# Final layer norm: finer statistics and earlier transposes for the last two prompt tiles, and one sample multiply moved between engines

A Trainium2 kernel in raw Bass, reviewed for correctness before it was run.

## The reference

~~~python
import math
import jax, jax.numpy as jnp
from jax import lax
import numpy as np
D_MODEL = 1024
BATCH = 1
SEQ = 512
DEPTH = 1
DEC_BATCH = 8
DEC_SEQ = 4
PAST_LEN = 256
PAGE_SIZE = 128
HEAD_DIM = 64
H_A = 6
H_B = 6
C_GROUPS = 4
C_GROUP_DIM = 64
W_A = H_A * HEAD_DIM
W_B = H_B * HEAD_DIM
W_C = C_GROUPS * C_GROUP_DIM
MIX_WIDTH = W_A + W_B + W_C
IN_WIDTH = 3 * W_A + 3 * W_B + 2 * W_C
MOBA_BLOCK = 256
MOBA_TOPK = 3
MOBA_QBLOCK = 64
SB_QBLOCK = 128
CHUNK = 128
D_FF = 4 * D_MODEL
DEEPNORM_ALPHA = (2 * DEPTH) ** 0.25
DEEPNORM_BETA = (8 * DEPTH) ** -0.25
LN_EPS = 1e-5
kernel_name = 'hymba_moba_stickbreak_gmlp_deepnorm_step'
def layer_norm(x, g, b):
    xf = x.astype(jnp.float32)
    mu = xf.mean(-1, keepdims=True)
    var = jnp.square(xf - mu).mean(-1, keepdims=True)
    return ((xf - mu) * lax.rsqrt(var + LN_EPS) * g + b).astype(x.dtype)
def alibi_slopes(n):
    def pow2(m):
        start = 2.0 ** (-8.0 / m)
        return [start ** (i + 1) for i in range(m)]
    p = 2 ** int(math.floor(math.log2(n)))
    s = pow2(p)
    if p < n:
        s = s + pow2(2 * p)[0::2][: n - p]
    return jnp.asarray(np.array(s, dtype=np.float32))
def moba_attention(q, k, v, q_pos, slopes, q_block):
    Bn, H, Q, D = q.shape
    L = k.shape[2]
    n_blk = -(-L // MOBA_BLOCK)
    pad = n_blk * MOBA_BLOCK - L
    k = jnp.pad(k, ((0, 0), (0, 0), (0, pad), (0, 0)))
    v = jnp.pad(v, ((0, 0), (0, 0), (0, pad), (0, 0)))
    kb = k.reshape(Bn, H, n_blk, MOBA_BLOCK, D)
    vb = v.reshape(Bn, H, n_blk, MOBA_BLOCK, D)
    k_mean = kb.astype(jnp.float32).mean(3)
    k_sel = min(MOBA_TOPK, n_blk)
    scale = HEAD_DIM ** -0.5
    blk_ids = jnp.arange(n_blk)
    offs = jnp.arange(MOBA_BLOCK)
    bi = jnp.arange(Bn)[:, None, None]
    hi = jnp.arange(H)[None, :, None]
    def attend(args):
        qc, pc = args
        qb = pc.shape[0]
        cur = pc // MOBA_BLOCK
        gate = jnp.einsum('bhqd,bhnd->bhqn', qc.astype(jnp.float32), k_mean)
        gate = jnp.where(blk_ids[None, :] < cur[:, None], gate, -jnp.inf)
        _, top = lax.top_k(gate, k_sel)
        sel_ok = top < cur[:, None]
        cur_b = jnp.broadcast_to(cur[:, None], (Bn, H, qb, 1))
        blocks = jnp.concatenate([top, cur_b], -1)
        ok = jnp.concatenate([sel_ok, jnp.ones(cur_b.shape, bool)], -1)
        ns = blocks.shape[-1]
        flat = blocks.reshape(Bn, H, qb * ns)
        kg = kb[bi, hi, flat].reshape(Bn, H, qb, ns, MOBA_BLOCK, D)
        vg = vb[bi, hi, flat].reshape(Bn, H, qb, ns, MOBA_BLOCK, D)
        kpos = blocks[..., None] * MOBA_BLOCK + offs
        s = jnp.einsum('bhqd,bhqnsd->bhqns', qc, kg).astype(jnp.float32) * scale
        dist = (pc[:, None, None] - kpos).astype(jnp.float32)
        s = s - slopes[:, None, None, None] * dist
        mask = ok[..., None] & (kpos <= pc[:, None, None])
        s = jnp.where(mask, s, -jnp.inf)
        p = jax.nn.softmax(s.reshape(Bn, H, qb, ns * MOBA_BLOCK), axis=-1)
        p = p.reshape(Bn, H, qb, ns, MOBA_BLOCK).astype(v.dtype)
        return jnp.einsum('bhqns,bhqnsd->bhqd', p, vg)
    nq = Q // q_block
    qs = q.reshape(Bn, H, nq, q_block, D).transpose(2, 0, 1, 3, 4)
    ps = q_pos.reshape(nq, q_block)
    out = lax.map(attend, (qs, ps))
    return out.transpose(1, 2, 0, 3, 4).reshape(Bn, H, Q, D)
def stick_breaking_attention(q, k, v, q_pos, q_block):
    Bn, H, Q, D = q.shape
    L = k.shape[2]
    kpos = jnp.arange(L)
    scale = HEAD_DIM ** -0.5
    def attend(args):
        qc, pc = args
        z = jnp.einsum('bhqd,bhld->bhql', qc, k).astype(jnp.float32) * scale
        before = kpos[None, :] < pc[:, None]
        log_keep = jnp.where(before, jax.nn.log_sigmoid(-z), 0.0)
        after = lax.cumsum(log_keep, axis=3, reverse=True) - log_keep
        a = jnp.where(before, jnp.exp(jax.nn.log_sigmoid(z) + after), 0.0)
        return jnp.einsum('bhql,bhld->bhqd', a.astype(v.dtype), v)
    nq = Q // q_block
    qs = q.reshape(Bn, H, nq, q_block, D).transpose(2, 0, 1, 3, 4)
    ps = q_pos.reshape(nq, q_block)
    out = lax.map(attend, (qs, ps))
    return out.transpose(1, 2, 0, 3, 4).reshape(Bn, H, Q, D)
def chunk_spatial_gating(u, v, w_s, b_s):
    Bn, T, G, gd = v.shape
    n = min(T, CHUNK)
    w = jnp.tril(w_s[:, :n, :n])
    vc = v.reshape(Bn, T // n, n, G, gd)
    mix = jnp.einsum('gts,bcsgd->bctgd', w, vc) + jnp.transpose(b_s[:, :n])[:, :, None]
    return u * mix.reshape(Bn, T, G, gd)
def gather_pages(cache_l, page_table):
    g = cache_l[page_table]
    return g.reshape(g.shape[0], g.shape[1] * g.shape[2], g.shape[3], g.shape[4])
def hybrid_layer(h, past, q_pos, moba_qb, sb_qb, slopes, w_in, w_out, w_s, b_s,
                 lnc_g, lnc_b, ln1_g, ln1_b, w_ff1, w_ff2, ln2_g, ln2_b):
    Bn, T, _ = h.shape
    z = h @ w_in
    sizes = (W_A, W_A, W_A, W_B, W_B, W_B, W_C, W_C)
    splits = [sum(sizes[: i + 1]) for i in range(len(sizes) - 1)]
    qa, ka, va, qb, kb, vb, uc, vc = jnp.split(z, splits, axis=-1)
    qa = qa.reshape(Bn, T, H_A, HEAD_DIM)
    ka = ka.reshape(Bn, T, H_A, HEAD_DIM)
    va = va.reshape(Bn, T, H_A, HEAD_DIM)
    qb = qb.reshape(Bn, T, H_B, HEAD_DIM)
    kb = kb.reshape(Bn, T, H_B, HEAD_DIM)
    vb = vb.reshape(Bn, T, H_B, HEAD_DIM)
    if past is None:
        fka, fva, fkb, fvb = ka, va, kb, vb
    else:
        pka, pva, pkb, pvb = past
        fka = jnp.concatenate([pka, ka], axis=1)
        fva = jnp.concatenate([pva, va], axis=1)
        fkb = jnp.concatenate([pkb, kb], axis=1)
        fvb = jnp.concatenate([pvb, vb], axis=1)
    bhld = lambda t: t.transpose(0, 2, 1, 3)
    o_a = moba_attention(bhld(qa), bhld(fka), bhld(fva), q_pos, slopes, moba_qb)
    o_b = stick_breaking_attention(bhld(qb), bhld(fkb), bhld(fvb), q_pos, sb_qb)
    uc = jax.nn.gelu(uc).reshape(Bn, T, C_GROUPS, C_GROUP_DIM)
    vc = layer_norm(jax.nn.gelu(vc).reshape(Bn, T, C_GROUPS, C_GROUP_DIM), lnc_g, lnc_b)
    o_c = chunk_spatial_gating(uc, vc, w_s, b_s)
    mixed = jnp.concatenate([
        o_a.transpose(0, 2, 1, 3).reshape(Bn, T, W_A),
        o_b.transpose(0, 2, 1, 3).reshape(Bn, T, W_B),
        o_c.reshape(Bn, T, W_C)], axis=-1)
    h = layer_norm(DEEPNORM_ALPHA * h + mixed @ w_out, ln1_g, ln1_b)
    f = jnp.square(jax.nn.relu(h @ w_ff1)) @ w_ff2
    h = layer_norm(DEEPNORM_ALPHA * h + f, ln2_g, ln2_b)
    return h, (ka, va, kb, vb, vc.reshape(Bn, T, W_C))
def setup_inputs(seed: int = 0) -> dict:
    key = jax.random.key(seed)
    ks = jax.random.split(key, 24)
    n_pages = PAST_LEN // PAGE_SIZE
    n_used = DEC_BATCH * n_pages
    n_pool = n_used + n_used // 4
    f32 = jnp.float32
    nrm = lambda k, shape, s: jax.random.normal(k, shape, f32) * s
    cshape = (DEPTH, n_pool, PAGE_SIZE, H_A, HEAD_DIM)
    cshape_b = (DEPTH, n_pool, PAGE_SIZE, H_B, HEAD_DIM)
    page_table = jax.random.permutation(ks[6], n_pool)[:n_used].astype(jnp.int32).reshape(DEC_BATCH, n_pages)
    w_in = nrm(ks[7], (DEPTH, D_MODEL, IN_WIDTH), D_MODEL ** -0.5)
    col = jnp.arange(IN_WIDTH)
    is_value = ((col >= 2 * W_A) & (col < 3 * W_A)) | ((col >= 3 * W_A + 2 * W_B) & (col < 3 * W_A + 3 * W_B))
    w_in = w_in * jnp.where(is_value, DEEPNORM_BETA, 1.0).astype(f32)
    return {
        'x_prompt': nrm(ks[0], (BATCH, SEQ, D_MODEL), 1.0),
        'x_sample': nrm(ks[1], (DEC_BATCH, DEC_SEQ, D_MODEL), 1.0),
        'cache_k_a': nrm(ks[2], cshape, 1.0),
        'cache_v_a': nrm(ks[3], cshape, 1.0),
        'cache_k_b': nrm(ks[4], cshape_b, 1.0),
        'cache_v_b': nrm(ks[5], cshape_b, 1.0),
        'page_table': page_table,
        'ln_in_g': 1.0 + nrm(ks[8], (D_MODEL,), 0.02),
        'ln_in_b': nrm(ks[9], (D_MODEL,), 0.02),
        'w_in': w_in,
        'w_out': nrm(ks[10], (DEPTH, MIX_WIDTH, D_MODEL), MIX_WIDTH ** -0.5 * DEEPNORM_BETA),
        'w_spatial': nrm(ks[11], (DEPTH, C_GROUPS, CHUNK, CHUNK), CHUNK ** -0.5),
        'b_spatial': 1.0 + nrm(ks[12], (DEPTH, C_GROUPS, CHUNK), 0.1),
        'ln_c_g': 1.0 + nrm(ks[13], (DEPTH, C_GROUPS, C_GROUP_DIM), 0.02),
        'ln_c_b': nrm(ks[14], (DEPTH, C_GROUPS, C_GROUP_DIM), 0.02),
        'ln1_g': 1.0 + nrm(ks[15], (DEPTH, D_MODEL), 0.02),
        'ln1_b': nrm(ks[16], (DEPTH, D_MODEL), 0.02),
        'w_ff1': nrm(ks[17], (DEPTH, D_MODEL, D_FF), D_MODEL ** -0.5 * DEEPNORM_BETA),
        'w_ff2': nrm(ks[18], (DEPTH, D_FF, D_MODEL), D_FF ** -0.5 * DEEPNORM_BETA),
        'ln2_g': 1.0 + nrm(ks[19], (DEPTH, D_MODEL), 0.02),
        'ln2_b': nrm(ks[20], (DEPTH, D_MODEL), 0.02),
    }
def reference(x_prompt, x_sample, cache_k_a, cache_v_a, cache_k_b, cache_v_b, page_table,
              ln_in_g, ln_in_b, w_in, w_out, w_spatial, b_spatial, ln_c_g, ln_c_b,
              ln1_g, ln1_b, w_ff1, w_ff2, ln2_g, ln2_b):
    slopes = alibi_slopes(H_A)
    hp = layer_norm(x_prompt, ln_in_g, ln_in_b)
    hs = layer_norm(x_sample, ln_in_g, ln_in_b)
    pos_p = jnp.arange(SEQ, dtype=jnp.int32)
    pos_s = PAST_LEN + jnp.arange(DEC_SEQ, dtype=jnp.int32)
    st_p = []
    st_s = []
    for l in range(DEPTH):
        params = (w_in[l], w_out[l], w_spatial[l], b_spatial[l], ln_c_g[l], ln_c_b[l],
                  ln1_g[l], ln1_b[l], w_ff1[l], w_ff2[l], ln2_g[l], ln2_b[l])
        hp, sp = hybrid_layer(hp, None, pos_p, min(MOBA_QBLOCK, SEQ), min(SB_QBLOCK, SEQ), slopes, *params)
        past = (gather_pages(cache_k_a[l], page_table), gather_pages(cache_v_a[l], page_table),
                gather_pages(cache_k_b[l], page_table), gather_pages(cache_v_b[l], page_table))
        hs, ss = hybrid_layer(hs, past, pos_s, 1, DEC_SEQ, slopes, *params)
        st_p.append(sp)
        st_s.append(ss)
    k_a_prompt = jnp.stack([s[0] for s in st_p])
    v_a_prompt = jnp.stack([s[1] for s in st_p])
    k_b_prompt = jnp.stack([s[2] for s in st_p])
    v_b_prompt = jnp.stack([s[3] for s in st_p])
    k_a_sample = jnp.stack([s[0] for s in st_s])
    v_a_sample = jnp.stack([s[1] for s in st_s])
    k_b_sample = jnp.stack([s[2] for s in st_s])
    v_b_sample = jnp.stack([s[3] for s in st_s])
    v_c_sample = jnp.stack([s[4] for s in st_s])
    return (hp, hs, k_a_prompt, v_a_prompt, k_b_prompt, v_b_prompt,
            k_a_sample, v_a_sample, k_b_sample, v_b_sample, v_c_sample)
_drawn_inputs = setup_inputs
def setup_inputs(seed=0):
    import zlib
    import numpy as np
    out = dict(_drawn_inputs(seed))
    spreads = {}
    factors = {'b_spatial': 2.86,
     'ln_c_b': 2.917,
     'ln1_g': 7.824,
     'ln1_b': 7.8,
     'ln2_g': 8.055,
     'ln2_b': 8.361}
    for name, (base, spread) in spreads.items():
        noise = np.random.default_rng([zlib.crc32(name.encode()), seed]).standard_normal(out[name].shape)
        drawn = base * np.exp(spread * noise) if base else spread * noise
        out[name] = __import__('jax').numpy.asarray(drawn.astype(out[name].dtype))
    for name, factor in factors.items():
        out[name] = (out[name] * factor).astype(out[name].dtype)
    return out
~~~

## The kernel before

This version passed the check below.

Parts that the change does not touch are left out, as marked.

~~~python
from contextlib import ExitStack
import numpy as np
from concourse import mybir
ALU = mybir.AluOpType
ACT = mybir.ActivationFunctionType
AX_X = mybir.AxisListType.X
F32 = mybir.dt.float32
F32R = mybir.dt.float32r
I32 = mybir.dt.int32
P = 128
D_MODEL = 1024
KT = D_MODEL // P
SEQ = 512
NB = 8
NQ = 4
NS = NB * NQ
T = SEQ + NS
QT = SEQ // P
CUT = NS + 2 * P
WIDE = (T - CUT, CUT)
SAMPLES, PROMPT = slice(0, NS), slice(NS, T)
HD = 64
H = 6
PAIRS = H // 2
W_ATT = H * HD
GROUPS = 4
W_C = GROUPS * HD
PAST = 256
PAGE = 128
PAGES = PAST // PAGE
CHUNK = 128
D_FF = 4 * D_MODEL
SCALE = HD ** -0.5
ALPHA = 2 ** 0.25
EPS = 1e-5
MOBA_BLOCK = 256
MOBA_TOPK = 3
assert max(SEQ, PAST + NQ) <= 2 * MOBA_BLOCK and MOBA_TOPK >= 2
SLOPES = [0.25, 0.0625, 0.015625, 0.00390625, 0.5, 0.125]
NEG = -1e30
SK = PAST + NS
IN_UNITS = 22
OUT_UNITS = D_MODEL // P
FG = 4
NG = D_FF // (P * FG)
FF_UNITS = 2 * NG * FG
UNITS = IN_UNITS + OUT_UNITS + FF_UNITS
STAGE = 2
RING = 4
ITEMS = 2 * PAIRS * QT * 2
STRASSEN = 2
ROUNDS = NG - STRASSEN
PRODUCTS = 7
PART = KT * P // 2
PARTS = 2 * PRODUCTS + 2 * FG
W_AT = (8, 9, 10, 4, 5, 6, 7, 0, 1, 2, 3)
EVEN = T // 2
UP_BANKS = 6
K_RING = 8
K_EARLY = 2
K_SLOT = (*range(8), 2, 3, 4, 5, 6, 7, 2, 3)
V_IN_KEYS = {(1, 2): 0, (1, 3): 1, (3, 0): 0, (3, 1): 1, (3, 2): 4, (3, 3): 5}
X_ORDER = (QT, *range(QT))
C_TILE = (2, 3, 0, 1)
Y_ORDER = (0, 1, QT, 2, 3)
def tile_cols(t):
    return SAMPLES if t == QT else slice(NS + P * t, NS + P * (t + 1))
def _pack(*sizes):
    at, out = 0, {}
# ... lines 70 to 73 left out
CONST, CONSTS = _pack(("ident", P), ("below_neg", P), ("upto", P), ("mean", P))
S_CONST, S_CONSTS = _pack(("s_bias", 2 * SK), ("s_neg", 2 * SK), ("s_head", W_ATT),
                          ("s_pick", 16), ("s_chunk", NS))
S_ROWS = 4 * SK
def hybrid_layer(nc, x_prompt, x_sample, weights, cache_k_a, cache_v_a, cache_k_b, cache_v_b,
# ... lines 79 to 88 left out
    kv_sample = [[o.rearrange("l b t h d -> (l b t) (h d)") for o in kv]
                 for kv in ((k_a_sample, v_a_sample), (k_b_sample, v_b_sample))]
    rows = [P] * QT + [NS]
    with ExitStack() as ctx:
        def sb(name, shape, dt=F32, to=None):
            return (to or ctx).enter_context(nc.sbuf_tensor(name, shape, dt))
        def sem(name):
            return ctx.enter_context(nc.semaphore(name))
# ... lines 97 to 136 left out
        z_c = sb("z_c", [P, 4, T], to=after_x)
        k_new = [sb(f"k_new{y}", [P, PAIRS, NS], to=after_x) for y in range(2)]
        kv_new = [sb(f"kv_new{y}", [NS, 2, W_ATT], to=after_x) for y in range(2)]
        pr = ExitStack()
        k_tok1 = sb("k_tok1", [P, QT, P], to=pr)
# ... lines 142 to 166 left out
        v_s = sb("v_s", [P, 4, (QT + 1) * GROUPS], to=sa)
        wbd = sb("wbd", [NS, GROUPS, NS], to=sa)
        lnc_col = sb("lnc_col", [P, 2], to=sa)
        bsp = sb("bsp", [P, 2, CHUNK], to=sa)
# ... lines 171 to 179 left out
        after_x.close()
        ff = ExitStack()
        sd_c = sb("sd_c", [P, 2, 3], to=ff)
        rstd_c = sb("rstd_c", [P, 2, 3], to=ff)
        rstd_d = sb("rstd_d", [P, 2, 3, P], to=ff)
        norm1 = ExitStack()
        sq = sb("sq", [P, KT, CUT], to=norm1)
        r_sum = sb("r_sum", [P, T], to=norm1)
        sq_sum = sb("sq_sum", [P, T], to=norm1)
        norm1.close()
        t_sum0 = sb("t_sum0", [P, KT // 2, EVEN], to=ff)
        after_t = sb("after_t", [P, P], to=ff)
        w_raw2 = sb("w_raw2", [P, STAGE, KT * P], to=ff)
        head = ExitStack()
        relu = sb("relu", [P, FG, T], to=head)
        head.close()
        kept = sb("kept", [P, 2, 4, EVEN], to=ff)
        hid = sb("hid", [P, 2, T], to=ff)
        up = ExitStack()
        t_hi = sb("t_hi", [P, 3, KT // 2, EVEN], F32R, to=up)
        t_lo = sb("t_lo", [P, 3, KT // 2, EVEN], F32R, to=up)
        t_late = ExitStack()
        t_sum1 = sb("t_sum1", [P, KT // 2, EVEN], to=t_late)
        t_sum2 = sb("t_sum2", [P, KT // 2, EVEN], to=t_late)
        t_late.close()
        s_sum = sb("s_sum", [P, 4, PART], to=up)
        after_s = sb("after_s", [P, P], to=up)
        up.close()
        wo = ExitStack()
        wo_hi = sb("wo_hi", [P, OUT_UNITS - RING, KT * P], F32R, to=wo)
        wo_lo = sb("wo_lo", [P, OUT_UNITS - RING, KT * P], F32R, to=wo)
        wo.close()
        ln2 = sb("ln2", [P, 2, D_MODEL], to=ff)
        gb = sb("gb", [2, D_MODEL], to=ff)
        y_pair = sb("y_pair", [P, 2], to=ff)
        y_rows = sb("y_rows", [2, P], to=ff)
        y_n = sb("y_n", [P, QT + 1, D_MODEL], to=ff)
        y_st = sb("y_st", [P, QT + 1, 12], to=ff)
        y_mv = sb("y_mv", [P, QT + 1, 2], to=ff)
        y_sd = sb("y_sd", [P, QT + 1], to=ff)
        y_rs = sb("y_rs", [P, QT + 1], to=ff)
        y_sh = sb("y_sh", [P, QT + 1], to=ff)
        ff.close()
        acc = ctx.enter_context(nc.psum_tensor("acc", [P, 4, 512], F32))
        s_bank = [ctx.enter_context(nc.psum_tensor(f"s_bank{j}", [P, 512], F32)) for j in range(2)]
        t_bank = ctx.enter_context(nc.psum_tensor("t_bank", [P, 512], F32))
        o_bank = ctx.enter_context(nc.psum_tensor("o_bank", [P, 512], F32))
        def c_(name, r=P, lo=0, hi=None):
            where, t = (CONST, cst) if name in CONST else (S_CONST, s_cst)
            at, n = where[name]
            if t is s_cst and at < S_ROWS:
                t = s_rows
            elif t is s_cst:
                at -= S_ROWS
            return t[0:r, at + lo:at + (n if hi is None else hi)]
# ... lines 235 to 312 left out
        head_squared, head_hi_done = sem("head_squared"), sem("head_hi_done")
        ln2_loaded = sem("ln2_loaded")
        y_turned = sem("y_turned")
        y_stat, y_aggregated = [sem(f"y_stat{o}") for o in range(QT + 1)], sem("y_aggregated")
        y_std = sem("y_std")
        y_rec = sem("y_rec")
        y_copied = sem("y_copied")
        y_pool_done = sem("y_pool_done")
        y_dve_done = sem("y_dve_done")
        y_written = sem("y_written")
        def x_rows_sb(t):
            return xin[0:rows[t], t, :]
        def x_step(q):
            hf, k = 1 - q // KT, q % KT
# ... lines 327 to 331 left out
            return acc[:, (q + 2) % 4, 0:WIDE[OUT_ORDER[q][0]]]
        def item(n):
            i, s = divmod(n, 8)
            return i, s, s // 2, s % 2, P * (s // 2 + 1)
        OWN = (slice(0, HD), slice(HD, P))
        Q_PARTS = (slice(0, 2 * P), slice(2 * P, SEQ))
        def k_st(i):
            return (m_hi, m_lo)[i % 2][:, 6:8, PROMPT]
        def s_score_bank(gi):
            return t_bank if gi else s_bank[0]
        def pt_bank(n):
            return t_bank[:, :] if n % 2 == 0 else acc[:, 2, :]
        def y_banks(o):
            return ((s_bank[0][:, :], s_bank[1][:, :]), (t_bank[:, :], o_bank[:, :]),
                    (acc[:, 2, :], acc[:, 3, :]))[o % 3]
        def last_bank(q):
            return acc[:, q % (4 if q < KT else 2), 0:WIDE[1 - q // KT]]
        TURNS = [(0, 0), (1, 0), (0, 1), (1, 1), (2, 0), (2, 1), (3, 0), (4, 0), (3, 1), (4, 1)]
        def turned(o, j):
            return TURNS.index((o, j)) + 1
        def keys_of(n):
            slot = K_SLOT[n]
            return k_t0[:, slot] if slot < K_EARLY else k_t[:, slot - K_EARLY]
        def keys_sem(n):
            return kp_loaded[K_SLOT[n]], 16 * PAGES * (K_SLOT[:n].count(K_SLOT[n]) + 1)
        def values_of(gi, b4, pg):
            if (gi, b4) in V_IN_KEYS:
                return keys_of(V_IN_KEYS[gi, b4])[:, pg].rearrange("p c k -> p (c k)")
            if gi == 1:
                return w_raw[:, b4, W_ATT * pg:W_ATT * (pg + 1)]
            return v_pg[:, b4 - 1, pg, :] if b4 else v_pg0[:, pg, :]
        def values_sem(gi, b4):
            return vp_loaded[4 * (gi % 2) + b4], 16 * PAGES * (gi // 2 + 1)
        NORM_TILES = ((2, P), (3, CUT // 3))
        def norm_bank(hf):
# ... lines 367 to 370 left out
        MLP_HEAD = [("up", 0), ("up", 1), ("down", 0)]
        MLP_TAIL = [("last", NG - 1)]
        UPS, DOWNS = FG, KT
# ... lines 374 to 378 left out
        OUT_ORDER = [(0, m) for m in range(RING)] + [(1, 0)] + [(0, m) for m in range(RING, KT)] \
            + [(1, m) for m in range(1, KT)]
        ACT0, DVE0 = act_reads(FF0), dve_reads(FF0)
        DVE_END = DVE0 + STRASSEN * UPS + NG * 2 * DOWNS
        UP_PAIRS = 2 * ROUNDS
        LAST_PART = ROUNDS * PARTS
        ALL_PARTS = LAST_PART + 2 * FG
        STEPS = 2 * PRODUCTS + 2 * DOWNS
# ... lines 387 to 443 left out
        LEFT, RIGHT = slice(0, EVEN), slice(EVEN, T)
        @block.sync
        def _(sp):
# ... lines 447 to 562 left out
                    load_part(v)
            def load_part(v):
                sp.dma_start(raw_at(v), weights[FF0 + 3 * FG + v]).then_inc(raw_sem(v)[0], 16)
            mlp(sp, segment, rounds)
            sp.wait_ge(half_done, HALF0 + STEPS * (ROUNDS - 1) + 2 * PRODUCTS)
            for j, row in enumerate((ln2_g, ln2_b)):
                sp.dma_start(gb[j:j + 1, :], row).then_inc(gb_loaded, 16)
            for j, row in enumerate((ln2_g, ln2_b)):
                sp.dma_start(ln2[:, j, :], row.to_broadcast([P, D_MODEL])).then_inc(ln2_loaded, 16)
            def store(o, j, done, count):
                t = Y_ORDER[o]
                dst = y_prompt[0, P * t:P * (t + 1), :] if t < QT else y_sample.rearrange("b t d -> (b t) d")
                sp.wait_ge(done, count)
                sp.dma_start(dst[:, 512 * j:512 * (j + 1)],
                             y_n[0:rows[t], o, 512 * j:512 * (j + 1)]).then_inc(y_written, 16)
            for n in range(5):
                store(n // 2, (1, 0)[n % 2], y_pool_done, 2 * (n + 1))
            store(4, 0, y_dve_done, 3)
            store(2, 0, y_pool_done, 12)
            store(4, 1, y_dve_done, 4)
            sp.wait_ge(y_written, 16 * 2 * (QT + 1))
            for j in range(2):
                sp.wait_ge(kv_out[j], 16 * 6)
            sp.wait_ge(samples_written, 16 * 5)
        @block.gpsimd
        def _(pool):
            def lo_part(slot, stage, u):
                pool.wait_ge(hi_done, u - 1)
                for a in range(0, KT * P, 2 * P):
                    part = slice(a, a + 2 * P)
                    op = pool.tensor_tensor(w_lo[:, slot, part], w_raw[:, stage, part],
                                            w_hi[:, slot, part].bitcast(F32), ALU.subtract)
                op.then_inc(lo_done, 1)
            pool.memset(eps[:, :], EPS).then_inc(zeroed, 1)
            pool.memset(eps1[:, :], EPS / ALPHA ** 2).then_inc(eps1_set, 1)
            for y in range(2):
                pool.memset(qbd[y][:, :, :, :], 0.0).then_inc(zeroed, 1)
# ... lines 600 to 645 left out
            for g in range(GROUPS):
                pool.tensor_tensor(wbd[:, g, :], wbd[:, g, :], c_("s_chunk", NS), ALU.mult).then_inc(wsp_ready, 1)
            for u in range(IN_UNITS + RING, FF0):
                pool.wait_ge(hi_done, u - 1)
# ... lines 650 to 660 left out
                    hi, lo = part_at(i)
                    src, _ = part_from(i)
                    pool.wait_ge(part_hi, i + 1)
                    for a in range(0, PART, 2 * P):
                        cols = slice(a, a + 2 * P)
                        op = pool.tensor_tensor(lo[:, cols], src[:, cols], hi[:, cols].bitcast(F32), ALU.subtract)
                    op.then_inc(part_lo, 1)
            mlp(pool, segment, rounds)
            pool.wait_ge(ln2_loaded, 32)
            pool.wait_ge(part_lo, ALL_PARTS)
            for k in range(KT):
                cols = slice(P * k, P * (k + 1))
                pool.tensor_tensor(w_raw[:, 0, cols], ln2[:, 0, cols], c_("ident"), ALU.mult).then_inc(diag_ready, 1)
            for n in range(6):
                o, j = n // 2, (1, 0)[n % 2]
                r, cols = rows[Y_ORDER[o]], slice(512 * j, 512 * (j + 1))
                y = y_n[0:r, o, cols]
                pool.wait_ge(y_copied, n + 1)
                pool.tensor_tensor(y, y, ln2[0:r, 0, cols], ALU.mult).then_inc(y_pool_done, 1)
                pool.wait_ge(y_pool_done, 2 * n + 1)
                pool.tensor_tensor(y, y, ln2[0:r, 1, cols], ALU.add).then_inc(y_pool_done, 1)
            pool.wait_ge(y_pool_done, 12)
        @block.scalar
        def _(act):
            def hi_part(slot, stage, u, used, loaded):
                if used is not None:
                    act.wait_ge(half_done, used)
                act.wait_ge(w_loaded[stage], loaded)
                act.activation(w_hi[:, slot, :], w_raw[:, stage, :], ACT.Copy).then_inc(hi_done, 1)
            def hi_unit(u):
                hi_part(u % RING, u % STAGE, u, max(3, 2 * (u - RING + 1)), 16 * (u // STAGE + 1))
            act.wait_ge(zeroed, 1)
            act.activation(warm[:, :], eps[:, :], ACT.Sqrt)
            def x_std_step(o):
                t = X_ORDER[o]
                r = rows[t]
                act.wait_ge(x_stat, 3 * (o + 1))
                act.activation(x_sd[0:r, t:t + 1], x_mv[0:r, t, 1:2], ACT.Sqrt,
                               bias=eps[0:r, 0:1]).then_inc(x_std, 1)
            def x_normal(o, cols):
                t = X_ORDER[o]
                r = rows[t]
                act.wait_ge(x_factors, 2 * (o + 1))
                act.activation(xin[0:r, t, cols], xin[0:r, t, cols], ACT.Identity, bias=x_sh[0:r, t:t + 1],
# ... lines 705 to 763 left out
            def stack_q_hi(i, part):
# ... lines 765 to 769 left out
                for h in range(2):
                    src = z_q[i % 2][OWN[h], NS + cols.start:NS + cols.stop]
                    for order in range(2):
                        act.activation(q_st[OWN[h ^ order], h, order, cols], src, ACT.Copy).then_inc(q_stack_hi, 1)
# ... lines 774 to 864 left out
            def keep_s_probs(g):
                act.wait_ge(s_probs_turned, g + 1)
                act.activation(s_pt[:, 0:2, :], o_bank[:, 0:2 * P], ACT.Copy).then_inc(s_probs_copied, 1)
                act.activation(s_pt[0:NS, 2, :], o_bank[0:NS, 2 * P:3 * P], ACT.Copy).then_inc(s_probs_copied, 1)
            keep_s_probs(0)
            s_softmax(1)
# ... lines 871 to 877 left out
            for gi in range(1, 5):
# ... lines 879 to 882 left out
                if gi == 4:
                    act.wait_ge(v_sample, 2)
                    act.dma_start(v_c_sample.rearrange("l b t c -> (l b t) c"),
                                  vt[0:NS, QT, :]).then_inc(samples_written, 16)
                    act.wait_ge(kv_new_ready, 6)
                    for yy in range(2):
# ... lines 889 to 1035 left out
            for o in range(QT + 1):
                r = rows[Y_ORDER[o]]
                act.wait_ge(y_aggregated, o + 1)
                act.activation(y_sd[0:r, o:o + 1] if o != 3 else y_pair[:, 1:2], y_mv[0:r, o, 1:2], ACT.Sqrt,
                               bias=eps[0:r, 0:1]).then_inc(y_std, 1)
                if o >= 3:
                    continue
                act.wait_ge(y_rec, 2 * (o + 1))
                for j in (1, 0):
                    act.activation(y_n[0:r, o, 512 * j:512 * (j + 1)], y_banks(o)[j][0:r, :], ACT.Identity,
                                   bias=y_sh[0:r, o:o + 1], scale=y_rs[0:r, o:o + 1]).then_inc(y_copied, 1)
            act.wait_ge(y_rows_turned, 1)
            act.activation(y_rows[:, :], acc[0:2, 0, 0:P], ACT.Copy).then_inc(y_rows_copied, 1)
            act.wait_ge(y_rec, 7)
            for j in range(2):
                act.wait_ge(y_gained, j + 1)
                cols = slice(512 * j, 512 * (j + 1))
                act.activation(y_n[:, 3, cols], acc[:, 2 + j, :], ACT.Copy, scale=y_rs[:, 3:4]).then_inc(y_act_done, 1)
                act.wait_ge(y_act_done, j + 1)
                act.dma_start(y_prompt[0, P * Y_ORDER[3]:P * (Y_ORDER[3] + 1), cols],
                              y_n[:, 3, cols]).then_inc(y_written, 16)
        @block.vector
        def _(dve):
            def x_scale(o):
                t = X_ORDER[o]
                r = rows[t]
                dve.wait_ge(x_std, o + 1)
                dve.reciprocal(x_rs[0:r, t:t + 1], x_sd[0:r, t:t + 1]).then_inc(x_factors, 1)
# ... lines 1064 to 1066 left out
            def x_stats(o, j):
                t = X_ORDER[o]
                r = rows[t]
                dve.wait_ge(x_half_loaded[t] if t < 2 and j == 0 else x_loaded[t], 16)
                dve.bn_stats(x_st[0:r, t, 6 * j:6 * j + 6],
                             xin[0:r, t, 512 * j:512 * (j + 1)]).then_inc(x_stat, 1)
                if j:
                    dve.wait_ge(x_stat, 3 * o + 2)
                    dve.bn_aggr(x_mv[0:r, t, :], x_st[0:r, t, :]).then_inc(x_stat, 1)
            def x_value(q):
                hf, k, bank, other = x_step(q)
# ... lines 1078 to 1130 left out
            def stack_q_lo(i, part):
                cols = Q_PARTS[part]
                for h in range(2):
                    dve.wait_ge(q_stack_hi, 8 * i + 4 * part + 2 * h + 1)
                    z = z_q[i % 2][OWN[h], NS + cols.start:NS + cols.stop]
                    hi = q_st[OWN[h], h, 0, cols].bitcast(F32)
                    for order in range(2):
# ... lines 1138 to 1182 left out
            for n in range(ITEMS + 4):
# ... lines 1184 to 1190 left out
                if n < ITEMS and s == 2:
                    y, p = divmod(i, PAIRS)
                    dve.wait_ge(kv_turned, 3 * i + 3)
                    dve.tensor_copy(kv_new[y][:, :, P * p:P * (p + 1)],
                                    acc[0:NS, 3, 0:2 * P].rearrange("t (w c) -> t w c", w=2)).then_inc(kv_new_ready, 1)
                if i >= 1 and s == 3:
                    dve.wait_ge(mhi_ready, i)
# ... lines 1198 to 1240 left out
            dve.wait_ge(vt_zero, 1)
            dve.tensor_copy(vt[0:NS, QT, :], s_bank[1][0:NS, 2 * P:4 * P]).then_inc(vt_copied, 1)
            dve.wait_ge(vt_read, 1)
            dve.wait_ge(vt_copied, 2)
# ... lines 1245 to 1257 left out
            tmp = vsq[:, :, :].rearrange("p t c -> p (t c)")
            def mix(j, cols, src, at, parts, width):
                done = 2 * (j + (2 if at >= 2 * SEQ else 0))
                n = parts * width
                tj = tmp[:, at:at + n].rearrange("p (c t) -> p c t", t=width)
                row = bsp[:, j, 0:width].rearrange("p (o t) -> p o t", o=1).to_broadcast([P, parts, width])
                dve.scalar_tensor_tensor(tj, src.rearrange("p (c t) -> p c t", t=width), lnc_col[:, j:j + 1], row,
                                         ALU.mult, ALU.add).then_inc(mix_steps, 1)
# ... lines 1266 to 1271 left out
            for gi in range(1, 5):
# ... lines 1273 to 1297 left out
                if gi == 3:
                    dve.wait_ge(mix_ready, 3)
                    for j in range(2):
                        mix(j, SAMPLES, s_bank[1][:, 64 + NS * j:64 + NS * (j + 1)], 2 * SEQ + NS * j, NB, NQ)
                if gi == 3:
                    mix_rest(2, SAMPLES)
                    dve.wait_ge(lnc_loaded, 32)
                    own = vt[0:NS, QT, :]
                    dve.tensor_tensor(own, own, lnc[0:NS, 0, :], ALU.mult).then_inc(v_sample, 1)
                    dve.wait_ge(v_sample, 1)
                    dve.tensor_tensor(own, own, lnc[0:NS, 1, :], ALU.add).then_inc(v_sample, 1)
            def centre(hf, ks):
                dve.wait_ge(mean_ready, hf + 1)
# ... lines 1311 to 1372 left out
            dve.wait_ge(rstd_spread, 2)
            for k in range(KT + 2):
                if k < KT:
                    normed(1, k)
                if k >= 2:
                    h1_rest(1, k - 2)
            def up_tile(j, par, cols, sq_sem, sq_count, hi_sem, hi_count):
                dve.tensor_tensor(hid[:, j % 2, cols], relu[:, j, cols], relu[:, j, cols], ALU.mult).then_inc(sq_sem, 1)
                dve.wait_ge(sq_sem, sq_count)
                dve.tensor_copy(m_hi[:, FG * par + j, cols], hid[:, j % 2, cols]).then_inc(hi_sem, 1)
                dve.wait_ge(hi_sem, hi_count)
                return dve.tensor_tensor(m_lo[:, FG * par + j, cols], hid[:, j % 2, cols],
                                         m_hi[:, FG * par + j, cols].bitcast(F32), ALU.subtract)
            def norm2_stats(o, j):
                r = rows[Y_ORDER[o]]
                dve.wait_ge(y_turned, turned(o, j))
                dve.bn_stats(y_st[0:r, o, 6 * j:6 * j + 6], y_banks(o)[j][0:r, :]).then_inc(y_stat[o], 1)
            def norm2_aggregate(o):
                r = rows[Y_ORDER[o]]
                dve.wait_ge(y_stat[o], 2)
                dve.bn_aggr(y_mv[0:r, o, :], y_st[0:r, o, :]).then_inc(y_aggregated, 1)
            def norm2_scale(o):
                r = rows[Y_ORDER[o]]
                dve.wait_ge(y_std, o + 1)
                dve.reciprocal(y_rs[0:r, o:o + 1],
                               y_sd[0:r, o:o + 1] if o != 3 else y_pair[:, 1:2]).then_inc(y_rec, 1)
                if o < 3:
                    dve.wait_ge(y_rec, 2 * o + 1)
                    dve.scalar_tensor_tensor(y_sh[0:r, o:o + 1], y_mv[0:r, o, 0:1], -1.0, y_rs[0:r, o:o + 1],
                                             ALU.mult, ALU.mult).then_inc(y_rec, 1)
            def norm2_centre(o, j):
                cols = slice(512 * j, 512 * (j + 1))
                dve.scalar_tensor_tensor(y_n[:, o, cols], y_banks(o)[j], y_mv[:, o, 0:1], ln2[:, 0, cols],
                                         ALU.subtract, ALU.mult).then_inc(y_dve_done, 1)
            def norm2_finish(o, j, centred_count):
                cols = slice(512 * j, 512 * (j + 1))
                dve.wait_ge(y_dve_done, centred_count)
                dve.scalar_tensor_tensor(y_n[:, o, cols], y_n[:, o, cols], y_rs[:, o:o + 1], ln2[:, 1, cols],
                                         ALU.mult, ALU.add).then_inc(y_dve_done, 1)
            def segment(kind, par, prev, c):
                if kind == "up" and prev is None:
# ... lines 1414 to 1477 left out
                else:
                    for q in range(2 * DOWNS):
                        hf, m = 1 - q // DOWNS, q % DOWNS
                        if q in (DOWNS + 1, DOWNS + 2, DOWNS + 4):
                            norm2_scale((DOWNS + 1, DOWNS + 2, DOWNS + 4).index(q))
                        dve.wait_ge(half_done, c["tile"] * 2 + q + 1)
                        dve.tensor_tensor(res[:, m, halves(hf)], res[:, m, halves(hf)],
                                          last_bank(q), ALU.add).then_inc(acc_dve, 1)
                        if q in (DOWNS - 2, DOWNS - 1):
                            norm2_stats(q - DOWNS + 2, 0)
                        if q in (DOWNS, DOWNS + 1):
                            norm2_stats(q - DOWNS, 1)
                            norm2_aggregate(q - DOWNS)
                        if q in (DOWNS + 2, DOWNS + 3):
                            norm2_stats(2, q - DOWNS - 2)
                        if q == DOWNS + 3:
                            norm2_aggregate(2)
                        if q == DOWNS + 5:
                            norm2_stats(3, 0)
                            norm2_stats(4, 0)
            def up_rest(j, par):
                dve.wait_ge(hid_hi_done, FG + j + 1)
                dve.tensor_tensor(m_lo[:, FG * par + j, :], hid[:, j % 2, :], m_hi[:, FG * par + j, :].bitcast(F32),
                                  ALU.subtract).then_inc(hid_lo_done, 1)
            def t_add(out, one, other):
                dve.tensor_tensor(out[:, :, :], one, other, ALU.subtract).then_inc(t_summed, 1)
            def t_rest(n, src, hi, lo):
                dve.wait_ge(norm1_hi, 2 * KT + n + 1)
                dve.tensor_tensor(lo, src[:, :, :], hi.bitcast(F32), ALU.subtract).then_inc(norm1_lo, 1)
            def s_sums(n):
                t, p = divmod(n, 2)
                v = 2 * FG * t + 2 * p
                if n:
                    dve.wait_ge(part_lo, PARTS * ((n - 1) // 2) + PRODUCTS * ((n - 1) % 2) + 5)
                dve.wait_ge(*raw_sem(v))
                dve.wait_ge(*raw_sem(v + 1))
                a11, a12 = raw_at(v)[:, 0:PART], raw_at(v)[:, PART:2 * PART]
# ... lines 1515 to 1561 left out
                        dve.scalar_tensor_tensor(hid[:, 1, :], hid[:, 1, :], 0.0, hid[:, 1, :], ALU.max,
                                                 ALU.mult).then_inc(hid_squared, 1)
                    if t + 1 < ROUNDS:
                        s_sums(2 * t + 2)
                    for m in range(DOWNS):
                        for hf in range(2):
                            dve.wait_ge(half_done, HALF0 + STEPS * t + 2 * PRODUCTS + 2 * m + hf + 1)
                            dve.tensor_tensor(res[:, m, halves(hf)], res[:, m, halves(hf)],
                                              acc[:, 2 * (m % 2) + hf, 0:WIDE[hf]], ALU.add).then_inc(acc_dve, 1)
                        if m == 0 and t + 1 < ROUNDS:
                            s_more(2 * t + 2)
                        if m == 2:
                            hidden_rest(n)
                        if m == 4 and t + 1 < ROUNDS:
                            s_sums(2 * t + 3)
                            s_more(2 * t + 3)
            mlp(dve, segment, rounds)
            norm2_stats(3, 1)
            norm2_aggregate(3)
            dve.wait_ge(y_aggregated, 4)
            dve.tensor_scalar(y_pair[:, 0:1], y_mv[:, 3, 0:1], -1.0, None, ALU.mult).then_inc(y_mean_neg, 1)
            norm2_stats(4, 1)
            norm2_aggregate(4)
            norm2_scale(3)
            dve.wait_ge(ln2_loaded, 32)
            dve.wait_ge(y_aggregated, 5)
            norm2_centre(4, 0)
            norm2_scale(4)
            norm2_centre(4, 1)
            dve.wait_ge(y_rec, 8)
            norm2_finish(4, 0, 1)
            norm2_finish(4, 1, 2)
            dve.wait_ge(y_dve_done, 4)
        @block.tensor
        def _(pe):
            def spin(count, width=SEQ):
                zeros = qbd[0][:, :, :, :].rearrange("p b c q -> p (b c q)")
                for _ in range(count):
                    pe.matmul(acc[:, 0, 0:width], zeros[:, 0:P], zeros[:, 0:width], start=True, stop=True)
            def turn_x(q, t):
                hf, k, bank, _ = x_step(q)
                at = 0 if t == QT else NS + P * t if t < 2 else P * (t - 2)
                mm = pe.transpose(bank[:, at:at + rows[t]], xin[0:rows[t], t, P * k:P * (k + 1)], ident(rows[t]))
                if t in (1, 3):
                    mm.then_inc(xt_ready, 1)
            pe.wait_ge(zeroed, 2)
            spin(4)
            pe.wait_ge(const_loaded, 32)
            for o, t in enumerate((QT, 0, 1)):
                pe.wait_ge(x_norm, o + 1)
# ... lines 1612 to 1717 left out
            def turn_kv(i, s):
# ... lines 1719 to 1729 left out
                else:
                    for w in range(2):
                        mm = pe.transpose(acc[0:NS, 3, P * w:P * (w + 1)], src[:, w, SAMPLES], ident(P))
                mm.then_inc(kv_turned, 1)
            def s_scores(gi):
# ... lines 1735 to 1824 left out
            for ct in range(2):
                mm = pe.transpose(s_bank[1][0:NS, P * (2 + ct):P * (3 + ct)], z_c[:, 2 + ct, SAMPLES], ident(P))
            mm.then_inc(vt_ready, 1)
            def turn_s_probs(g):
# ... lines 1829 to 1834 left out
                pe.transpose(o_bank[:, P:2 * P], s_prob[:, P:2 * P], ident(P))
                pe.transpose(o_bank[0:NS, 2 * P:3 * P], s_prob[:, 2 * P:SK], ident(P)).then_inc(s_probs_turned, 1)
            def s_values(g):
                y = g // 2
# ... lines 1839 to 1841 left out
                for pg in range(PAGES + 1):
                    for b4 in range(4):
# ... lines 1844 to 1849 left out
                        else:
                            mm = pe.matmul(s_bank[0][r, 0:W_ATT], s_pt[0:NS, 2, r], kv_new[y][:, 1, :], start=False,
                                           stop=True, tile_position=(0, 32 * b4))
                mm.then_inc(s_values_done, 1)
# ... lines 1854 to 1872 left out
            def mix_samples():
                pe.wait_ge(s_lo_done, 3)
                pe.wait_ge(wsp_ready, 2 * GROUPS)
                for j in range(2):
                    for g2 in range(2):
                        g = 2 * j + g2
                        mm = pe.matmul(s_bank[1][HD * g2:HD * (g2 + 1), 64 + NS * j:64 + NS * (j + 1)],
                                       vt[0:NS, QT, HD * g:HD * (g + 1)], wbd[:, g, :], start=True, stop=True)
                mm.then_inc(mix_ready, 1)
            def offset_rows():
# ... lines 1883 to 2008 left out
            def segment(kind, par, prev, c):
# ... lines 2010 to 2048 left out
                            a, d = (0, 2 * (m - 1)) if m else (-first[0], -first[1])
                            pe.wait_ge(acc_act, c["act"] + a)
                            pe.wait_ge(acc_dve, c["dve"] + d)
                            both_halves((FF0 + j) % RING, lambda f: slice(2 * P * f + P * mj, 2 * P * f + P * (mj + 1)),
                                        m_hi, m_lo, [FG * par + f for f in range(FG)], 2 * (m % 2))
                else:
                    pe.wait_ge(hid_lo_done, (c["down"] + 1) * FG)
                    pe.wait_ge(up_kept, 2 * UP_PAIRS)
                    pe.wait_ge(up_added, 7 * UP_PAIRS)
                    for q in range(2 * DOWNS):
                        hf, m = 1 - q // DOWNS, q % DOWNS
                        if q < DOWNS and m % 2 == 0:
                            pe.wait_ge(part_lo, LAST_PART + m + 2)
                        if q <= KT:
                            pe.wait_ge(acc_dve, c["dve"] + (q - 3 if q >= 4 else 0 if q >= 2 else -2))
                        else:
                            pe.wait_ge(acc_dve, c["dve"] + q - 1)
                        down_part(LAST_PART + 2 * (m // 2), m % 2, par, last_bank(q), hf)
                        if q in (5, 6):
                            pe.wait_ge(acc_dve, c["dve"] + 4)
                            turn_stream(q - 5, 0)
                        if q == KT:
                            pe.wait_ge(acc_dve, c["dve"] + KT)
                            turn_stream(0, 1)
                            turn_stream(1, 1)
                        if q == KT + 1:
                            turn_stream(2, 0)
                            turn_stream(2, 1)
                        if q == KT + 5:
                            pe.wait_ge(acc_dve, c["dve"] + KT + 4)
                            pe.wait_ge(y_copied, 2)
                            turn_stream(3, 0)
                            pe.wait_ge(y_copied, 4)
                            turn_stream(4, 0)
            def turn_stream(o, j, ms=range(4)):
                t = Y_ORDER[o]
                for m in ms:
                    mm = pe.transpose(y_banks(o)[j][0:rows[t], P * m:P * (m + 1)],
                                      res[:, 4 * j + m, tile_cols(t)], ident(P))
                if ms[-1] == 3:
                    mm.then_inc(y_turned, 1)
            mlp(pe, segment, rounds)
            pe.wait_ge(acc_dve, DVE_END - 1)
            pe.wait_ge(diag_ready, KT)
            pe.wait_ge(y_copied, 6)
            for o in (3, 4):
                turn_stream(o, 1, range(3))
            pe.wait_ge(acc_dve, DVE_END)
            for o in (3, 4):
                turn_stream(o, 1, range(3, 4))
            for j in range(2):
                for m in range(4):
                    pe.matmul(acc[:, 2 + j, P * m:P * (m + 1)], res[:, 4 * j + m, tile_cols(Y_ORDER[3])],
                              w_raw[:, 0, P * (4 * j + m):P * (4 * j + m + 1)], start=(m == 0), stop=False)
            pe.wait_ge(y_mean_neg, 1)
            pe.wait_ge(y_std, 4)
            pe.transpose(acc[0:2, 0, 0:P], y_pair[:, :], ident(P)).then_inc(y_rows_turned, 1)
            pe.wait_ge(y_rows_copied, 1)
            pe.wait_ge(gb_loaded, 32)
            for j in range(2):
                pe.matmul(acc[:, 2 + j, :], y_rows[:, :], gb[:, 512 * j:512 * (j + 1)], start=False,
                          stop=True).then_inc(y_gained, 1)
def constants():
    c = np.zeros((P, CONSTS + SEQ), np.float32)
# ... lines 2113 to 2139 left out
    put("s_pick", (bb // NQ == b) & (bb % NQ == q) & (h < H))
    a, d = np.arange(NS)[:, None], np.arange(NS)[None, :]
    put("s_chunk", (a // NQ == d // NQ) & (a % NQ <= d % NQ))
    return c, s
def split_units(w_in, w_out, w_ff1, w_ff2):
# ... lines 2145 to 2154 left out
    def down(g):
        rows = w_ff2[P * FG * g:P * FG * (g + 1)]
        return [columns(rows, 2 * P * j, 2 * P) for j in range(FG)]
    units += up(0)
    for g in range(1, NG):
# ... lines 2160 to 2164 left out
_OUTS = [("y_prompt", (1, SEQ, D_MODEL)), ("y_sample", (NB, NQ, D_MODEL)),
# ... lines 2166 to 2170 left out
def kernel(x_prompt, x_sample, cache_k_a, cache_v_a, cache_k_b, cache_v_b, page_table, ln_in_g,
# ... lines 2172 to 2193 left out
    for name, v in arrays.items():
        arrays[name] = v = np.ascontiguousarray(v)
        args.append(nc.dram_tensor(name, v.shape, mybir.dt.from_np(v.dtype), kind="ExternalInput").ap())
    for name, shape in _OUTS:
        args.append(nc.dram_tensor(name, shape, F32, kind="ExternalOutput").ap())
# ... lines 2199 to 2202 left out
~~~

## The change

The change shortens the kernel's tail after the last down projection. The second half of streams 3 and 4 is turned in smaller pieces, the first piece before the last down product, and the vector engine takes their statistics over 256-column quarters as the pieces arrive, so only one quarter per stream is left at the end. The gain multiply for the first half of the sample rows moves from the pool engine to the vector engine. Semaphore counts and the statistics buffer are adjusted to match.

~~~diff
--- before.py
+++ after.py
@@ -213,9 +213,9 @@
         gb = sb("gb", [2, D_MODEL], to=ff)
         y_pair = sb("y_pair", [P, 2], to=ff)
         y_rows = sb("y_rows", [2, P], to=ff)
         y_n = sb("y_n", [P, QT + 1, D_MODEL], to=ff)
-        y_st = sb("y_st", [P, QT + 1, 12], to=ff)
+        y_st = sb("y_st", [P, QT + 1, 24], to=ff)
         y_mv = sb("y_mv", [P, QT + 1, 2], to=ff)
         y_sd = sb("y_sd", [P, QT + 1], to=ff)
         y_rs = sb("y_rs", [P, QT + 1], to=ff)
         y_sh = sb("y_sh", [P, QT + 1], to=ff)
@@ -345,9 +345,9 @@
             return ((s_bank[0][:, :], s_bank[1][:, :]), (t_bank[:, :], o_bank[:, :]),
                     (acc[:, 2, :], acc[:, 3, :]))[o % 3]
         def last_bank(q):
             return acc[:, q % (4 if q < KT else 2), 0:WIDE[1 - q // KT]]
-        TURNS = [(0, 0), (1, 0), (0, 1), (1, 1), (2, 0), (2, 1), (3, 0), (4, 0), (3, 1), (4, 1)]
+        TURNS = [(0, 0), (1, 0), (0, 1), (1, 1), (2, 0), (2, 1), (3, 0), (4, 0), (3, 2), (4, 2), (3, 3), (4, 3)]
         def turned(o, j):
             return TURNS.index((o, j)) + 1
         def keys_of(n):
             slot = K_SLOT[n]
@@ -576,11 +576,11 @@
                 sp.dma_start(dst[:, 512 * j:512 * (j + 1)],
                              y_n[0:rows[t], o, 512 * j:512 * (j + 1)]).then_inc(y_written, 16)
             for n in range(5):
                 store(n // 2, (1, 0)[n % 2], y_pool_done, 2 * (n + 1))
-            store(4, 0, y_dve_done, 3)
-            store(2, 0, y_pool_done, 12)
-            store(4, 1, y_dve_done, 4)
+            store(4, 0, y_dve_done, 4)
+            store(2, 0, y_pool_done, 11)
+            store(4, 1, y_dve_done, 5)
             sp.wait_ge(y_written, 16 * 2 * (QT + 1))
             for j in range(2):
                 sp.wait_ge(kv_out[j], 16 * 6)
             sp.wait_ge(samples_written, 16 * 5)
@@ -674,13 +674,16 @@
             for n in range(6):
                 o, j = n // 2, (1, 0)[n % 2]
                 r, cols = rows[Y_ORDER[o]], slice(512 * j, 512 * (j + 1))
                 y = y_n[0:r, o, cols]
-                pool.wait_ge(y_copied, n + 1)
-                pool.tensor_tensor(y, y, ln2[0:r, 0, cols], ALU.mult).then_inc(y_pool_done, 1)
-                pool.wait_ge(y_pool_done, 2 * n + 1)
+                if n < 5:
+                    pool.wait_ge(y_copied, n + 1)
+                    pool.tensor_tensor(y, y, ln2[0:r, 0, cols], ALU.mult).then_inc(y_pool_done, 1)
+                    pool.wait_ge(y_pool_done, 2 * n + 1)
+                else:
+                    pool.wait_ge(y_dve_done, 1)
                 pool.tensor_tensor(y, y, ln2[0:r, 1, cols], ALU.add).then_inc(y_pool_done, 1)
-            pool.wait_ge(y_pool_done, 12)
+            pool.wait_ge(y_pool_done, 11)
         @block.scalar
         def _(act):
             def hi_part(slot, stage, u, used, loaded):
                 if used is not None:
@@ -1386,12 +1389,17 @@
             def norm2_stats(o, j):
                 r = rows[Y_ORDER[o]]
                 dve.wait_ge(y_turned, turned(o, j))
                 dve.bn_stats(y_st[0:r, o, 6 * j:6 * j + 6], y_banks(o)[j][0:r, :]).then_inc(y_stat[o], 1)
+            def norm2_quarters(o, j, qs):
+                dve.wait_ge(y_turned, turned(o, j))
+                for q in qs:
+                    dve.bn_stats(y_st[:, o, 6 * q:6 * q + 6],
+                                 y_banks(o)[q // 2][:, 256 * (q % 2):256 * (q % 2 + 1)]).then_inc(y_stat[o], 1)
             def norm2_aggregate(o):
-                r = rows[Y_ORDER[o]]
-                dve.wait_ge(y_stat[o], 2)
-                dve.bn_aggr(y_mv[0:r, o, :], y_st[0:r, o, :]).then_inc(y_aggregated, 1)
+                r, parts = rows[Y_ORDER[o]], 2 if o < 3 else 4
+                dve.wait_ge(y_stat[o], parts)
+                dve.bn_aggr(y_mv[0:r, o, :], y_st[0:r, o, 0:6 * parts]).then_inc(y_aggregated, 1)
             def norm2_scale(o):
                 r = rows[Y_ORDER[o]]
                 dve.wait_ge(y_std, o + 1)
                 dve.reciprocal(y_rs[0:r, o:o + 1],
@@ -1492,10 +1500,17 @@
                             norm2_stats(2, q - DOWNS - 2)
                         if q == DOWNS + 3:
                             norm2_aggregate(2)
                         if q == DOWNS + 5:
-                            norm2_stats(3, 0)
-                            norm2_stats(4, 0)
+                            norm2_quarters(3, 0, range(2))
+                            norm2_quarters(4, 0, range(2))
+                            dve.wait_ge(ln2_loaded, 32)
+                            dve.wait_ge(y_copied, 6)
+                            dve.tensor_tensor(y_n[0:NS, 2, 0:512], y_n[0:NS, 2, 0:512], ln2[0:NS, 0, 0:512],
+                                              ALU.mult).then_inc(y_dve_done, 1)
+                        if q == DOWNS + 6:
+                            norm2_quarters(3, 2, range(2, 3))
+                            norm2_quarters(4, 2, range(2, 3))
             def up_rest(j, par):
                 dve.wait_ge(hid_hi_done, FG + j + 1)
                 dve.tensor_tensor(m_lo[:, FG * par + j, :], hid[:, j % 2, :], m_hi[:, FG * par + j, :].bitcast(F32),
                                   ALU.subtract).then_inc(hid_lo_done, 1)
@@ -1575,24 +1590,24 @@
                         if m == 4 and t + 1 < ROUNDS:
                             s_sums(2 * t + 3)
                             s_more(2 * t + 3)
             mlp(dve, segment, rounds)
-            norm2_stats(3, 1)
+            norm2_quarters(3, 3, range(3, 4))
             norm2_aggregate(3)
             dve.wait_ge(y_aggregated, 4)
             dve.tensor_scalar(y_pair[:, 0:1], y_mv[:, 3, 0:1], -1.0, None, ALU.mult).then_inc(y_mean_neg, 1)
-            norm2_stats(4, 1)
+            norm2_quarters(4, 3, range(3, 4))
             norm2_aggregate(4)
             norm2_scale(3)
             dve.wait_ge(ln2_loaded, 32)
             dve.wait_ge(y_aggregated, 5)
             norm2_centre(4, 0)
             norm2_scale(4)
             norm2_centre(4, 1)
             dve.wait_ge(y_rec, 8)
-            norm2_finish(4, 0, 1)
-            norm2_finish(4, 1, 2)
-            dve.wait_ge(y_dve_done, 4)
+            norm2_finish(4, 0, 2)
+            norm2_finish(4, 1, 3)
+            dve.wait_ge(y_dve_done, 5)
         @block.tensor
         def _(pe):
             def spin(count, width=SEQ):
                 zeros = qbd[0][:, :, :, :].rearrange("p b c q -> p (b c q)")
@@ -2062,8 +2077,12 @@
                         if q <= KT:
                             pe.wait_ge(acc_dve, c["dve"] + (q - 3 if q >= 4 else 0 if q >= 2 else -2))
                         else:
                             pe.wait_ge(acc_dve, c["dve"] + q - 1)
+                        if q == 2 * DOWNS - 1:
+                            pe.wait_ge(y_copied, 4)
+                            for o in (3, 4):
+                                turn_stream(o, 1, range(2))
                         down_part(LAST_PART + 2 * (m // 2), m % 2, par, last_bank(q), hf)
                         if q in (5, 6):
                             pe.wait_ge(acc_dve, c["dve"] + 4)
                             turn_stream(q - 5, 0)
@@ -2084,16 +2103,16 @@
                 t = Y_ORDER[o]
                 for m in ms:
                     mm = pe.transpose(y_banks(o)[j][0:rows[t], P * m:P * (m + 1)],
                                       res[:, 4 * j + m, tile_cols(t)], ident(P))
-                if ms[-1] == 3:
+                if ms[-1] in (1, 3):
                     mm.then_inc(y_turned, 1)
             mlp(pe, segment, rounds)
             pe.wait_ge(acc_dve, DVE_END - 1)
             pe.wait_ge(diag_ready, KT)
             pe.wait_ge(y_copied, 6)
             for o in (3, 4):
-                turn_stream(o, 1, range(3))
+                turn_stream(o, 1, range(2, 3))
             pe.wait_ge(acc_dve, DVE_END)
             for o in (3, 4):
                 turn_stream(o, 1, range(3, 4))
             for j in range(2):
~~~

## The check

The check is the build for the chip, then a run in the instruction-level simulator with its race detector on. The run must end, and the outputs must be finite and agree with the reference within bounds. The ways it can end:

A. it passes
B. a data race: two accesses to the same memory (SBUF, PSUM or DRAM) that nothing orders, a PSUM bank conflict among them
C. a semaphore race: a wait that different increments can meet, or an increment or clear that is not ordered with a wait and can change what the wait sees
D. deadlock or hang: instructions wait on each other for ever, whether the build finds the cycle, the simulator stops, or the run times out
E. NaN or inf turns up in an output or on the way
F. wrong values: finite, but they differ from the reference by more than the check allows
G. a read of memory that was never written or still holds another tile's data, or an access out of bounds
H. the build refuses the kernel: no space, an operand or instruction that the hardware rules do not allow, or a check of the builder such as low-precision accumulation
I. the chip stops the program with an error

## The review, before the run

**PSUM banks of streams 3 and 4 (least trusted).** `y_banks(3)[1]` is `s_bank[1]` and `y_banks(4)[1]` is `o_bank`, one 2 KiB bank each.

- At `q == 15` PE writes columns 0:256 of both banks with `turn_stream(o, 1, range(2))`, raising `y_turned` to 9 and 10.
- At `q == DOWNS + 6` DVE reads those columns with `norm2_quarters(3, 2, range(2, 3))` and the same call for stream 4.
- After the segment PE writes columns 256:384 of the same banks with `turn_stream(o, 1, range(2, 3))`.

That later write waits for `acc_dve` at `DVE_END - 1`, `diag_ready`, and `y_copied` 6. `DVE_END - 1` is `c["dve"] + 15`, the increment of the `q == 14` add. DVE issues that add before the two quarter reads, so the wait does not cover them. `y_copied` 6 is ACT's work on stream 2, and `diag_ready` is the pool's; neither depends on the reads.

Only the next wait, `acc_dve` at `DVE_END`, follows them in DVE order. It guards the `range(3, 4)` transposes, not the `range(2, 3)` ones.

The columns are disjoint, but the bank and quadrants are the same. The Trainium skill's PSUM page makes a TensorE write beside a VectorE read in one bank and quadrant a collision, even at different columns. The old code read each bank only after its fourth transpose, so it had no such pair.

The last `down_part` sits between the PE steps, so the two may well miss each other in time, but no semaphore orders them. Moving the `range(2, 3)` transposes behind `DVE_END`, or behind a count on the quarter reads, would close it.

**First use of those banks.** PE waits for `y_copied` 4 before the early transposes, so ACT has copied streams 0 and 1. Their statistics came earlier through `y_rec`. Safe.

**`res` at the early transposes.** They read `res` tiles 4 and 5, written at `q` 12 and 13. The `q == 15` wait is `c["dve"] + 14`, which covers both. Safe.

**`y_turned`.** Eight increments for the earlier turns, then 9 and 10, then 11 and 12. `range(2, 3)` ends in 2 and does not increment. This matches `TURNS`. Safe.

**`y_stat` and shapes.** Streams 3 and 4 get 2 + 1 + 1 = 4 increments, and `norm2_aggregate` waits for 4 and reads 24 values. Streams 0 to 2 still use 2 and 12. Quarters are equal in count, so the aggregate is right. Both late streams have 128 rows.

**`y_dve_done`.** The sample multiply makes 1, the centres 2 and 3, the finishes 4 and 5. Finish waits 2 and 3, stores 4 and 5, and the closing wait 5 all agree.

**`y_pool_done`.** Five pairs make 10 and the last add 11. `store(2, 0, y_pool_done, 11)` and the final wait agree. Each of these semaphores has one incrementing engine.

**Moved multiply.** DVE waits for `ln2_loaded` 32 and `y_copied` 6, the copy of stream 2 with `j = 0`. The pool waits for `y_dve_done` 1 before its add on the same columns. ACT, DVE, pool and store are chained.

**Deadlock.** DVE at `q == 13` waits for `y_turned` 8, issued by PE after its own `q == 13` product. PE needs only `c["dve"] + 12` and `y_copied` 4 there. `y_copied` 6 follows `norm2_scale(2)` at `q == 12`. At `q == 14` DVE waits for turns that need only the `q == 13` add. No cycle.

**Space.** `y_st` grows by 240 bytes per partition. From `ln2` onward the region is about 33.9 KB against 34,816 bytes for `up`, which shares the base. The shifted small tiles still lie over `s_sum`, as before.

**Numerics and uninitialised reads.** All 24 values are written before aggregation. No dtype changes.

Chances: A 0.29, B 0.62, C 0.02, D 0.02, E 0.01, F 0.01, G 0.01, H 0.01, I 0.01.

Forecast: B.

## The result

The version failed with a data race.

~~~text
PsumBankConflict: PSUM bank conflict (core 0): PE WRITE(s_bank1) and the earlier DVE READ(s_bank1) both use PSUM bank 5, partitions 0-31, and nothing orders them: the earlier instruction is DVE instruction #790 and engine PE is only synchronized with DVE instructions through #789. Two engines may not access one 2048-byte PSUM bank within the same 32-partition quadrant at the same time, reads included and whether or not their bytes overlap (here partitions 0-127 on DVE and 0-127 on PE): the bank is one single-ported RAM per partition and the hardware does not arbitrate. On trn2 the NEFF runs to completion and NRT reports TRAINIUM_NC_ERROR_TYPE_PSUM_COLLISION (NRT_EXEC_COMPLETED_WITH_ERR, code 1004), a colliding read can return corrupted data and a colliding Activation or DVE write is mostly dropped; measured for every pairing of a PE write, an Activation read or write and a DVE read or write in one block, clean across quadrants and across banks. Order the two with a semaphore wait, or put them on different banks. (neuron-cc's scheduler fences such pairs, in a pass concourse does not run; Tile serializes the accesses to each PSUM bank.)
Prior Instruction I-4516 : DVE BNStats wait:S[y_turned]>=9 out=[dt.float32@y_st_set+84:[[120, 128], [1, 6]]] in=[dt.float32@s_bank1_set:[[512, 128], [1, 256]]]  update:S[y_stat3]++1
Current Instruction I-10514 :  PE Matmult wait:S[y_copied]>=6 out=[dt.float32@s_bank1_set+256:[[512, 128], [1, 128]]] in=[dt.float32@cst_set:[[512, 128], [1, 128]], dt.float32@res_set+3552:[[4352, 128], [1, 128]]] start_tensor_calc=True stop_tensor_calc=True is_transpose=True tile_size=(128, 128) tile_position=(0, 0) 
~~~

## The repair

A later version passed the same check. Against the failing version:

~~~diff
--- before.py
+++ after.py
@@ -2105,18 +2105,19 @@
                     mm = pe.transpose(y_banks(o)[j][0:rows[t], P * m:P * (m + 1)],
                                       res[:, 4 * j + m, tile_cols(t)], ident(P))
                 if ms[-1] in (1, 3):
                     mm.then_inc(y_turned, 1)
             mlp(pe, segment, rounds)
             pe.wait_ge(acc_dve, DVE_END - 1)
             pe.wait_ge(diag_ready, KT)
             pe.wait_ge(y_copied, 6)
             for o in (3, 4):
+                pe.wait_ge(y_stat[o], 3)
                 turn_stream(o, 1, range(2, 3))
             pe.wait_ge(acc_dve, DVE_END)
             for o in (3, 4):
                 turn_stream(o, 1, range(3, 4))
             for j in range(2):
                 for m in range(4):
                     pe.matmul(acc[:, 2 + j, P * m:P * (m + 1)], res[:, 4 * j + m, tile_cols(Y_ORDER[3])],
                               w_raw[:, 0, P * (4 * j + m):P * (4 * j + m + 1)], start=(m == 0), stop=False)
             pe.wait_ge(y_mean_neg, 1)
~~~

## Why

The fault is a PSUM bank conflict between two steps that the change created by turning the second halves of streams 3 and 4 in three pieces.

For stream 3, `y_banks(3)[1]` is `s_bank[1]`. The three events on that bank that matter here are these.

1. PE, at `q == 2 * DOWNS - 1`, runs `turn_stream(o, 1, range(2))`. It writes columns 0:256 and raises `y_turned` to 9.
2. DVE, at `q == DOWNS + 6`, runs `norm2_quarters(3, 2, range(2, 3))`. It waits for `y_turned` 9 and reads columns 0:256.
3. PE, after `mlp(pe, segment, rounds)`, runs `turn_stream(o, 1, range(2, 3))` and writes columns 256:384.

Nothing orders step 3 after step 2. In front of step 3 stand `pe.wait_ge(acc_dve, DVE_END - 1)`, `pe.wait_ge(diag_ready, KT)` and `pe.wait_ge(y_copied, 6)`.

The first counts the `q == 14` add, which DVE issues immediately before the quarter read. The second is the pool's work. The third is ACT's copy of stream 2, which needs DVE only up to `norm2_scale(2)` at `q == 12`. The `DVE_END` wait would cover the read, but it comes after step 3.

The message fits this number by number. The prior instruction is a BNStats waiting for `S[y_turned]>=9` and writing `y_st_set+84`, which is 3 × 24 + 6 × 2: stream 3, quarter 2. The current one writes `s_bank1_set+256` from `res_set+3552`. With T = 544 that is 6 × 544 + 32 + 256: tile 6, prompt rows 256 to 383, so stream 3 with m = 2. PE is synchronized through DVE #789 and the read is #790, which agrees with the wait on the add.

The columns are disjoint, but bank and quadrants are the same, and the tool counts that as a conflict. The old code had no such pair: DVE read each bank only after its fourth transpose. The change put a read between the first and second pieces and left the second piece with the waits of the old `range(3)` loop.

Stream 4 repeats the pattern on `o_bank`. The message names only the `s_bank1` pair; by the same reading of the code the `o_bank` pair was unordered too.

The repair is one line, `pe.wait_ge(y_stat[o], 3)`, before each `range(2, 3)` transpose. `y_stat[3]` and `y_stat[4]` each rise to 2 with quarters 0 and 1, to 3 with quarter 2 and to 4 with quarter 3, all from DVE. Quarter 3 needs a `y_turned` that PE raises only later, so 3 means that quarter 2 has been read. The increment sits on the reading instruction itself, so this is a real order and not a silenced check. The index `o` matters: stream 4's read is issued after stream 3's, and a wait on `y_stat[3]` alone would not cover it.

The wait adds no cycle. Quarter 2 needs `y_turned` 9 and 10, which PE raises before reaching the wait. The repaired version passed the check.

Moving the `range(2, 3)` loop behind `DVE_END` should also work, though those transposes would then start later (not run). The evidence does not show whether the two accesses overlapped in time.

## On a chip

It can do harm on a chip if the two accesses overlap: the Trainium skill's PSUM page reports that a TensorE write beside a VectorE read in one bank and quadrant raises a collision error, with status 1004, and mostly returns wrong data to the reader, which here would spoil the statistics of the last norm. Whether the last down product keeps them apart in time is not shown, and nothing in the code guarantees it.

## The review in hindsight

The review was right, and its forecast of B named the pair the tool reported. What decided it was counting the wait: "`DVE_END - 1` is `c["dve"] + 15`, the increment of the `q == 14` add", followed by the observation that DVE issues that add before the quarter reads. It then checked that `y_copied` 6 and `diag_ready` do not reach the reads by another route, and that `DVE_END` comes one loop too late.

One real flaw is the weighting. It left 0.29 for A, with the remark that the two "may well miss each other in time". The check has a race detector on, and its message speaks of accesses that "nothing orders". Once no semaphore chain was found, the likely timing should have counted for little.

## What to carry to other kernels

When a PSUM bank that used to be filled whole and then read is now filled in pieces with a read between them, treat every later piece as a write that must wait for that read, even if the columns are disjoint. Ordering goes by bank and 32-partition quadrant. Re-derive the waits of each piece after a split: when a counter is incremented by an engine's compute instruction, a wait on it covers the compute work which that engine issued up to that increment, so a read placed just after the counted instruction is outside it. An increment on the reading instruction is a direct thing to wait for, one per bank.
